# A change to a kernel

A Trainium2 kernel in raw Bass. Each change is traced through the code before it is run; then its result is given, and at the end why.

## The inputs

From the reference program:

~~~python
D_MODEL = 1024
BATCH = 1
SEQ = 1024
DEPTH = 1
PLE_DIM = 256
EPS = 1e-6
N_HEADS = 8
QK_NOPE = 64
QK_ROPE = 32
QK_HEAD = QK_NOPE + QK_ROPE
V_HEAD = 64
Q_LORA = 256
KV_LORA = 128
ROPE_THETA = 10000.0
Q_BLOCK = 128
ATTN_WIDTH = N_HEADS * V_HEAD
POOL_WINDOWS = (2, 4, 8, 16)
POOL_GROUPS = 4
POOL_WIDTH = 512
POOL_GROUP_DIM = POOL_WIDTH // POOL_GROUPS
N_EXPERTS = 32
TOP_K = 4
D_EXPERT = 1024
SWIGLU_ALPHA = 1.702
SWIGLU_LIMIT = 7.0
EXPERT_BLOCK = 128
IN_SPLITS = (Q_LORA, Q_LORA + KV_LORA, Q_LORA + KV_LORA + QK_ROPE,
             Q_LORA + KV_LORA + QK_ROPE + POOL_WIDTH)
IN_PROJ_WIDTH = Q_LORA + KV_LORA + QK_ROPE + POOL_WIDTH + 2 * D_MODEL
kernel_name = "hybrid_mla_pool_moe_ple_block"
~~~

The reference program's inputs, by name, type and shape:

~~~text
x: float32 [1, 1024, 1024]
p: float32 [1, 1, 1024, 256]
positions: int32 [1, 1024]
g_mix: float32 [1, 1024]
w_in: float32 [1, 1024, 2976]
g_q_lat: float32 [1, 256]
w_q_b: float32 [1, 256, 768]
g_kv_lat: float32 [1, 128]
w_kv_b: float32 [1, 128, 1024]
g_q_head: float32 [1, 96]
g_k_nope: float32 [1, 64]
g_k_rope: float32 [1, 32]
w_pool: float32 [1, 4, 128, 128]
pool_scale: float32 [1, 512]
w_attn_out: float32 [1, 512, 1024]
w_pool_out: float32 [1, 512, 1024]
w_o: float32 [1, 1024, 1024]
g_ffn: float32 [1, 1024]
w_router: float32 [1, 1024, 32]
b_router: float32 [1, 32]
w_gate_up: float32 [1, 32, 1024, 2048]
b_gate_up: float32 [1, 32, 2048]
w_down: float32 [1, 32, 1024, 1024]
b_down: float32 [1, 32, 1024]
g_ple: float32 [1, 1024]
w_ple_gate: float32 [1, 1024, 1024]
w_ple: float32 [1, 256, 1024]
~~~

## The kernel

This version passes the check below. Parts that the changes do not touch are left out, as marked.

~~~python
from contextlib import ExitStack
import numpy as np
import concourse.bass as bass
from concourse import mybir
ALU = mybir.AluOpType
ACT = mybir.ActivationFunctionType
AX = mybir.AxisListType
F32 = mybir.dt.float32
BF16 = mybir.dt.bfloat16
I32 = mybir.dt.int32
U32 = mybir.dt.uint32
P = 128
# ... lines 13 to 19 left out
BANK = 512
# ... lines 21 to 42 left out
def view(arena, start, *dims):
    flat = arena[:, start:start + int(np.prod(dims))]
    if len(dims) == 1:
        return flat
    names = "abc"[:len(dims)]
    return flat.rearrange(
        f"p ({' '.join(names)}) -> p {' '.join(names)}", **{n: d for n, d in zip(names, dims)})
def build(nc, x, p, positions, g_mix, w_in, g_q_lat, w_q_b, g_kv_lat, w_kv_b, g_q_head, g_k_nope,
          g_k_rope, w_pool, pool_scale, w_attn_out, w_pool_out, w_o, g_ffn, w_router, b_router,
          w_gate_up, b_gate_up, w_down, b_down, g_ple, w_ple_gate, w_ple, out):
    S, D = x.shape[1:]
    T = S // P
    K = D // P
    QL, KL = g_q_lat.shape[1], g_kv_lat.shape[1]
    HD = g_q_head.shape[1]
    NOPE, ROPE = g_k_nope.shape[1], g_k_rope.shape[1]
    HALF = ROPE // 2
    H = w_q_b.shape[2] // HD
    V = w_kv_b.shape[2] // H - NOPE
    LAT = QL + KL + ROPE
    G, C = w_pool.shape[1:3]
    POOL = G * C
    GATE_A = LAT + POOL
    GATE_P = GATE_A + D
    E = w_router.shape[2]
    FF = w_down.shape[2]
    KF = FF // P
    PLE = p.shape[3]
    KP = PLE // P
    AW = H * V
    KA, KO = AW // P, POOL // P
# ... lines 74 to 77 left out
    w_in, w_q_b, w_kv_b, w_attn_out, w_pool_out, w_o = (
# ... lines 79 to 85 left out
    with ExitStack() as top:
        def sb(name, shape, dt=F32, ctx=top):
            return ctx.enter_context(nc.sbuf_tensor(name, shape, dt))
        arena_w = sb("arena_w", [P, 3 * 8192])
        arena_h = sb("arena_h", [P, 8192])
        arena_m = sb("arena_m", [P, 8192])
        arena_a = sb("arena_a", [P, 8192])
# ... lines 93 to 100 left out
        bias_gu = sb("bias_gu", [P, E * 2 * KF])
        bias_dn = sb("bias_dn", [P, E * K])
        banks = [top.enter_context(nc.psum_tensor(f"bank{i}", [P, BANK], F32)) for i in range(8)]
        always = top.enter_context(nc.semaphore("always"))
        def wait_value(eng, sem, value):
            if not isinstance(value, int):
                value = eng.to_reg(value)
                eng.wait_ge(always, 1)
            eng.wait_ge(sem, value)
        hT = view(arena_h, 0, K, S)
        mT = view(arena_m, 0, K, S)
        attnT = view(arena_a, 0, KA, S)
        mixedT = view(arena_a, KA * S, KO, S)
        q_full = view(arena_w, 0, T, H, HD)
# ... lines 115 to 120 stand in the diff
            sems = {}
            def sem(n):
                if n not in sems:
                    sems[n] = ctx.enter_context(nc.semaphore(f"{name}_{n}"))
                return sems[n]
# ... lines 126 to 128 left out
        def front():
            ctx, sem = stage("front")
            PAD = POOL_WINDOWS[-1]
            with ctx:
# ... lines 133 to 142 left out
                q_tmp = view(arena_m, 1408, H, HD)
# ... lines 144 to 158 left out
                pooled = sb("f_pooled", [P, G * P], ctx=ctx)[:, :].rearrange("p (g t) -> p g t", g=G)
# ... lines 160 to 169 left out
                w_lat = view(arena_w, spare_w, K, LAT)
                w_q = view(arena_w, spare_w + K * LAT, 2, H * HD)
                w_kv = view(arena_w, spare_w + K * LAT + 2 * H * HD, H * (NOPE + V))
# ... lines 173 to 180 stand in the diff
                with nc.Block() as block:
                    @block.sync
                    def _(sp):
                        sp.dma_start(xt[0], x2d[0:P, :]).then_inc(sem("x0"), 16)
                        sp.dma_start(gain_row[:, :], g_mix[0].partition_broadcast(P)).then_inc(sem("gain"), 16)
                        for h in (0, 1):
                            rows = slice(h * D // 2, (h + 1) * D // 2)
                            sp.dma_start(w_lat[:, 4 * h:4 * h + 4, :], w_in[rows, 0:LAT].rearrange("(k p) n -> p k n", p=P)).then_inc(sem(f"w_lat{h}"), 16)
                        sp.dma_start(xt[1], x2d[P:2 * P, :]).then_inc(sem("x1"), 16)
                        for g in (0, 1):
                            sp.dma_start(w_u[g], w_in[:, LAT + g * C:LAT + (g + 1) * C].rearrange("(k p) n -> p k n", p=P)).then_inc(sem("w_u01"), 16)
                        sp.dma_start(w_q, w_q_b.rearrange("(k p) n -> p k n", p=P)).then_inc(sem("w_q"), 16)
                        sp.dma_start(w_kv, w_kv_b).then_inc(sem("w_kv"), 16)
                        for g in (2, 3):
                            sp.dma_start(w_u[g], w_in[:, LAT + g * C:LAT + (g + 1) * C].rearrange("(k p) n -> p k n", p=P)).then_inc(sem("w_u23"), 16)
                        sp.dma_start(w_mix, w_pool.rearrange("o g c d -> c (o g) d")).then_inc(sem("w_mix"), 16)
# ... lines 197 to 202 stand in the diff
                        pool.memset(ident[:, :], 0.0).then_inc(sem("pc"), 1)
                        pool.iota(iota_e[:, :], pattern=[[1, E]], base=0, channel_multiplier=0,
# ... lines 205 to 228 left out
                        pool.sem_inc(sem("rotated"), 2)
                        def rotate(n, b):
                            wait_value(pool, sem("q_tmp"), n + 1)
# ... lines 232 to 235 left out
                            pool.tensor_tensor(qr, q_tmp[:, :, NOPE:HD],
                                               gq[:, :, NOPE:HD].broadcast_to([P, H, ROPE]), ALU.mult).then_inc(sem("pr"), 1)
# ... lines 238 to 255 left out
                            pool.tensor_tensor(krr, kra, krb, ALU.add).then_inc(sem("pk"), 1)
                            wait_value(pool, sem("pk"), 5 * n + 5)
# ... lines 258 to 263 stand in the diff
                            pe.wait_ge(sem("xn_ready"), n + 1)
                            if n >= 2:
                                pe.wait_ge(sem("latT"), n - 1)
                            if n >= 3:
                                pe.wait_ge(sem("mixed"), n - 2)
                            for k in range(K):
                                t = pe.transpose((TP0, TP1)[k // 4][:, (k % 4) * P:(k % 4 + 1) * P],
                                                 xt[n % 2][:, k * P:(k + 1) * P], ident[:, :])
                            t.then_inc(sem("xT_psum"), 1)
# ... lines 273 to 287 left out
                        def heads(n):
# ... lines 289 to 292 left out
                            else:
                                pe.wait_ge(sem("q_tmp"), n)
# ... lines 295 to 300 left out
                            if n:
                                pe.wait_ge(sem("k_tmp"), n)
                                pe.wait_ge(sem("v_kept"), n)
# ... lines 304 to 306 left out
                        def pool_channels(n, groups):
                            if groups[0] == 0:
                                if n:
                                    pe.wait_ge(sem("u_kept"), n)
                                else:
                                    pe.wait_ge(sem("w_u01"), 32)
                            elif n == 0:
                                pe.wait_ge(sem("w_u23"), 32)
                            for g in groups:
                                for k in range(K):
                                    m = pe.matmul(U[:, g * P:(g + 1) * P], w_u[g][:, k, :], hT[:, k, columns(n)],
                                                  start=(k == 0), stop=(k == K - 1))
                            if groups[-1] == G - 1:
                                m.then_inc(sem("u_psum"), 1)
                        def mix(n):
                            pe.wait_ge(sem("pooled"), n + 1)
                            if n == 0:
                                pe.wait_ge(sem("w_mix"), 16)
                            else:
                                pe.wait_ge(sem("mixed"), n)
                            for g in range(G):
                                m = pe.matmul(MIX[:, g * P:(g + 1) * P], w_mix[:, g, :], pooled[:, g, :], start=True, stop=True)
                            m.then_inc(sem("mix_psum"), 1)
# ... lines 330 to 332 left out
                        for n in range(T - 1):
                            turn(n)
                            if n:
                                pool_channels(n - 1, (0, 1))
                            latents(n)
                            if n:
                                turn_latents(n - 1)
                                pool_channels(n - 1, (2, 3))
                                if n >= 2:
# ... lines 342 to 364 stand in the diff
                            act.wait_ge(sem("reduced"), 2)
                            act.activation(cc[:, :, 0:HALF], red, ACT.Sin).then_inc(sem("angles"), 1)
                            act.activation(cc[:, :, HALF:ROPE], red, ACT.Sin).then_inc(sem("angles"), 1)
                            act.activation(sn[:, :, 0:HALF], ang, ACT.Sin, scale=-1.0).then_inc(sem("angles"), 1)
                            act.activation(sn[:, :, HALF:ROPE], ang, ACT.Sin).then_inc(sem("angles"), 1)
                        def scale(n):
                            b = n % 2
                            act.wait_ge(sem(f"x{b}"), 16 * (n // 2 + 1))
                            act.activation(junk_x, xt[b], ACT.Square, scale=float(D) ** -0.5, accum_out=ms[b]).then_inc(sem("a_ms"), 1)
                            act.wait_ge(sem("a_ms"), n + 1)
                            act.activation(rms[b], ms[b], ACT.Sqrt, bias=eps[:, :]).then_inc(sem("rms"), 1)
                        def turn(n):
                            act.wait_ge(sem("xT_psum"), n + 1)
                            act.activation(hT[:, 0:4, columns(n)], TP0[:, :].rearrange("p (k t) -> p k t", t=P), ACT.Copy).then_inc(sem("hT_act"), 1)
# ... lines 379 to 385 left out
                        def squares(n):
# ... lines 387 to 389 left out
                            for j, bank in enumerate((Q0, Q1)):
                                act.activation(sq_q[:, 4 * j:4 * j + 4, :].rearrange("p h d -> p (h d)"), bank[:, 0:H * HD // 2],
                                               ACT.Square, scale=float(HD) ** -0.5).then_inc(sem("sq"), 1)
                            act.wait_ge(sem("kv_psum"), n + 1)
                            for j, bank in enumerate((KV0, KV1)):
                                kv = bank[:, :].rearrange("p (h d) -> p h d", d=NOPE + V)
                                act.activation(sq_k[:, 4 * j:4 * j + 4, :], kv[:, :, 0:NOPE],
                                               ACT.Square, scale=float(NOPE) ** -0.5).then_inc(sem("sq"), 1)
                        def keep_v(n):
# ... lines 399 to 401 left out
                            m.then_inc(sem("v_kept"), 1)
# ... lines 403 to 405 left out
                        def keep_u(n):
                            act.wait_ge(sem("u_psum"), n + 1)
                            if n >= 2:
                                act.wait_ge(sem("pooled"), n - 1)
                            if n:
                                act.wait_ge(sem("u_kept"), n)
                                act.activation(uT[n % 2][:, :, 0:PAD], uT[1 - n % 2][:, :, P:PAD + P], ACT.Copy)
                            act.activation(uT[n % 2][:, :, PAD:PAD + P], U[:, :].rearrange("p (g t) -> p g t", t=P), ACT.Copy).then_inc(sem("u_kept"), 1)
                        def keep_mix(n):
                            act.wait_ge(sem("mix_psum"), n + 1)
                            if n == 0:
                                act.wait_ge(sem("scale_c"), 16)
                            for g in range(G):
                                m = act.activation(mixedT[:, g, columns(n)], MIX[:, g * P:(g + 1) * P], ACT.Copy, scale=scale_c[:, g:g + 1])
                            m.then_inc(sem("mixed"), 1)
# ... lines 421 to 423 left out
                        for n in range(T):
# ... lines 425 to 427 left out
                            if n + 1 < T:
                                scale(n + 1)
# ... lines 430 to 432 left out
                            if n == 0:
# ... lines 434 to 454 stand in the diff
                        c1 = 6.28125
# ... lines 456 to 488 left out
                        def scale(n):
                            b = n % 2
                            dve.wait_ge(sem("rms"), n + 1)
                            dve.reciprocal(rstd[b], rms[b]).then_inc(sem("v_rstd"), 1)
                            if n == 0:
                                dve.wait_ge(sem("gain"), 16)
                            dve.wait_ge(sem("v_rstd"), n + 1)
                            dve.scalar_tensor_tensor(xt[b], xt[b], rstd[b], gain_row[:, :], ALU.mult, ALU.mult).then_inc(sem("xn_ready"), 1)
                        def turn(n):
                            dve.wait_ge(sem("xT_psum"), n + 1)
                            dve.tensor_copy(hT[:, 4:8, columns(n)], TP1[:, :].rearrange("p (k t) -> p k t", t=P)).then_inc(sem("hT_dve"), 1)
                        def latent(n):
# ... lines 501 to 505 left out
                            dve.wait_ge(sem("rotated"), n + 1)
# ... lines 507 to 509 left out
                            dve.tensor_scalar(latn[b][:, QL:QL + KL], BL[:, QL:QL + KL], rs3[:, 1:2], None, ALU.mult).then_inc(sem("latn"), 1)
# ... lines 511 to 514 left out
                        def heads(n):
# ... lines 516 to 522 left out
                            dve.wait_ge(sem("rotated"), n + 2)
                            dve.wait_ge(sem("v_rsh"), n + 1)
                            for j, bank in enumerate((Q0, Q1)):
                                m = dve.tensor_tensor(q_tmp[:, 4 * j:4 * j + 4, :],
                                                      bank[:, 0:H * HD // 2].rearrange("p (h d) -> p h d", d=HD),
                                                      rsh[:, 4 * j:4 * j + 4].unsqueeze(2).broadcast_to([P, 4, HD]), ALU.mult)
                            m.then_inc(sem("q_tmp"), 1)
                            for j, bank in enumerate((KV0, KV1)):
                                kv = bank[:, :].rearrange("p (h d) -> p h d", d=NOPE + V)
                                m = dve.tensor_tensor(k_tmp[:, 4 * j:4 * j + 4, :], kv[:, :, 0:NOPE],
                                                      rsh[:, H + 4 * j:H + 4 * j + 4].unsqueeze(2).broadcast_to([P, 4, NOPE]), ALU.mult)
                            m.then_inc(sem("k_tmp"), 1)
                        def windows(n):
# ... lines 536 to 541 stand in the diff
                                into, lo = sums[j % 2], 2 * shift - 1
                                dve.tensor_tensor(into[:, j:G, lo:TW], src[:, j:G, lo:TW], src[:, j:G, lo - shift:TW - shift],
                                                  ALU.add).then_inc(sem("sum"), 1)
                                dve.wait_ge(sem("sum"), step + j + 1)
                                src, shift = into, 2 * shift
                            if n:
                                dve.wait_ge(sem("mix_psum"), n)
                            for g, window in enumerate(POOL_WINDOWS):
                                first = PAD + (window if n == 0 else 0)
                                m = dve.scalar_tensor_tensor(pooled[:, g, first - PAD:P], sums[g % 2][:, g, first:TW], 1.0 / window,
                                                             u[:, g, first:TW], ALU.mult, ALU.subtract)
                                if n == 0:
                                    dve.tensor_tensor(pooled[:, g, 0:window], sums[g % 2][:, g, PAD:first], inv_n[:, 0:window],
                                                      ALU.mult).then_inc(sem("edge"), 1)
# ... lines 556 to 563 stand in the diff
                                heads(n - 2)
                            if n + 1 < T:
                                scale(n + 1)
# ... lines 567 to 570 left out
                            latent(n)
                        heads(T - 2)
# ... lines 573 to 581 stand in the diff
                qTh = [view(arena_m, 1024 * b, S) for b in (0, 1)]
# ... lines 583 to 592 stand in the diff
                rtotal = [view(arena_w, base + 4 + b, 1) for b in (0, 1)]
                maskb = sb("a_mask", [P, P], BF16, ctx=ctx)
                identb = sb("a_ident", [P, P], BF16, ctx=ctx)
                SCALE = float(1.0 / np.sqrt(HD))
                score = [banks[0:2], banks[2:4]]
                turn = banks[4:6]
# ... lines 599 to 604 stand in the diff
                            pool.sem_clear(s)
                        pool.memset(maskb[:, :], 0.0).then_inc(sem("c"), 1)
# ... lines 607 to 610 left out
                        def fetch(h, b):
                            if not isinstance(h, int):
                                wait_value(pool, sem("o_psum"), 2 * h - 2)
                            pool.tensor_copy(qst[b], q_full[:, :, bass.ds(h, 1), :].rearrange("p t o d -> p t (o d)"))
# ... lines 615 to 621 stand in the diff
                        return [(src, dst[b], half) for src, dst in ((qst[b], qTh), (kst[b], kTh)) for half in (0, 1)]
                    def is_first(h):
                        return isinstance(h, int) and h == 0
                    def head_loop(eng, start, body):
                        start()
                        body(0, 0, True, 0)
                        with eng.Fori(0, HP - 1) as i:
                            body(2 * i + 1, 1, True, i)
                            body(2 * i + 2, 0, True, i + 1)
                        body(H - 1, 1, False, HP - 1)
# ... lines 632 to 639 stand in the diff
                                    wait_value(pe, sem("qk_kept"), 4 * h + (j - 1))
                                for t in range(4):
                                    m = pe.transpose(turn[half][0:HD, t * P:(t + 1) * P], src[:, 4 * half + t, :], ident[:, :])
                                m.then_inc(sem("qk_psum"), 1)
                        def scores(h, b, s):
                            if s == 0:
                                wait_value(pe, sem("qk_kept"), 4 * h + 4)
                            if not (is_first(h) and s < AHEAD):
# ... lines 648 to 701 left out
                    def _(act):
                        def keep_q(h, b):
                            for j, (src, dst, half) in enumerate(fills(h, b)):
                                wait_value(act, sem("qk_psum"), 4 * h + (j + 1))
                                act.activation(dst[0:HD, half * BANK:(half + 1) * BANK], turn[half][0:HD, :], ACT.Copy).then_inc(sem("qk_kept"), 1)
                        def exps(h, s):
# ... lines 708 to 711 left out
                            if two:
                                act.activation(prob[s % 2][:, 0:BANK], pair[0][:, :], ACT.Exp, bias=negmax[s % 2], scale=SCALE,
                                               accum_out=total[s % 2])
                                act.activation(prob[s % 2][:, BANK:(s + 1) * P], pair[1][:, 0:(s - 3) * P], ACT.Exp, bias=negmax[s % 2],
                                               scale=SCALE, accum_out=total2[s % 2]).then_inc(sem("exps"), 1)
# ... lines 717 to 720 left out
                        def step(h, b, s, more, pair):
# ... lines 722 to 726 left out
                            if s >= 4:
                                act.activation(probT[s % 2][:, 4:s + 1, :].rearrange("p t q -> p (t q)"), turn[1][:, 0:(s - 3) * P],
                                               ACT.Copy).then_inc(sem("probT_kept"), 1)
# ... lines 730 to 733 left out
                            if s == 0 and not is_first(h):
                                keep_out(h - 1, 1 - b, pair if b else pair - 1, 1)
                        def keep_out(h, b, pair, half):
                            wait_value(act, sem("o_psum"), 2 * h + (half + 1))
                            rows = attnT[b * V:(b + 1) * V, bass.ds(pair, 1), :].rearrange("p o s -> p (o s)")
# ... lines 739 to 745 stand in the diff
                        def body(h, b, more, pair):
                            for s in range(T):
# ... lines 748 to 751 left out
                    @block.vector
                    def _(dve):
# ... lines 754 to 769 left out
                        def step(h, b, s, more):
# ... lines 771 to 782 left out
                            elif more:
                                maxes(h + 1, s + AHEAD - T)
                            wait_value(dve, sem("probT_psum"), 12 * h + (sum(1 + (j > 3) for j in range(s)) + 1))
# ... lines 786 to 792 stand in the diff
                            for s in range(T):
                                step(h, b, s, more)
                        head_loop(dve, start, body)
        def merge():
            ctx, sem = stage("merge")
            with ctx:
                WB = 8192
                wga = [view(arena_w, WB + 3072 * b, K, P) for b in (0, 1)]
# ... lines 801 to 803 left out
                sig = [[view(arena_w, WB + 6144 + 512 * (2 * n + j), BANK) for j in (0, 1)] for n in (0, 1)]
                prod = [[view(arena_w, WB + 8192 + 512 * (2 * n + j), BANK) for j in (0, 1)] for n in (0, 1)]
                with nc.Block() as block:
                    @block.sync
                    def _(sp):
                        def columns(lo, c):
                            if isinstance(c, int):
                                return slice(lo + c * P, lo + (c + 1) * P)
                            return bass.ds(c * P + lo, P)
                        def load(c, b):
                            s = sem(f"w{b}")
                            sp.dma_start(wga[b], w_in[:, columns(GATE_A, c)].rearrange("(k p) n -> p k n", p=P)).then_inc(s, 16)
# ... lines 816 to 845 stand in the diff
                        column(K - 1, 1)
                    @block.scalar
# ... lines 848 to 874 stand in the diff
                        column(K - 1, 1)
                    @block.gpsimd
                    def _(pool):
                        def column(c, b):
                            for n in (0, 1):
                                wait_value(pool, sem("psum_read"), 2 * c + (n + 1))
                                pool.tensor_tensor(mT[:, bass.ds(c, 1), n * BANK:(n + 1) * BANK].rearrange("p o s -> p (o s)"),
                                                   prod[n][0], prod[n][1], ALU.add).then_inc(sem("merged"), 1)
                        pair_loop(pool, K, column)
        def route():
            ctx, sem = stage("route")
            with ctx:
# ... lines 887 to 933 left out
                with nc.Block() as block:
                    @block.sync
                    def _(sp):
# ... lines 937 to 943 left out
                        def store(n, b):
# ... lines 945 to 948 left out
                            sp.sem_inc(sem("rows_free"), 1)
                        sp.sem_inc(sem("rows_free"), 2)
# ... lines 951 to 963 left out
                    def _(pool):
# ... lines 965 to 973 left out
                        def fetch(n, b):
                            if not isinstance(n, int):
                                wait_value(pool, sem("x1_psum"), n - 1)
                            pool.tensor_copy(mts[b], mT[:, :, bass.ds(n * P, P)]).then_inc(sem("fetched"), 1)
                        def scatter(n, b):
# ... lines 979 to 985 left out
                            pool.sem_inc(sem("dst_free"), 1)
                        pool.sem_inc(sem("dst_free"), 2)
# ... lines 988 to 1000 left out
                    def _(pe):
                        def project(n, b, between):
                            if isinstance(n, int) and n == 0:
                                tile = mT[:, :, 0:P]
                            else:
                                wait_value(pe, sem("fetched"), n)
# ... lines 1007 to 1040 left out
                    def _(act):
                        def norm(n, b):
                            wait_value(act, sem("x1_sum"), n + 1)
                            act.activation(junk, x1[b], ACT.Square, scale=float(D) ** -0.5, accum_out=ms).then_inc(sem("ms"), 1)
                            wait_value(act, sem("ms"), n + 1)
                            act.activation(rms, ms, ACT.Sqrt, bias=eps[:, :]).then_inc(sem("rms"), 1)
                        def keep(n, b):
                            wait_value(act, sem("h2T_psum"), n + 1)
                            act.activation(h2T[b][:, 0:4, :].rearrange("p k t -> p (k t)"), TB0[:, :], ACT.Copy).then_inc(sem("h2T"), 1)
# ... lines 1050 to 1064 left out
                    def _(dve):
# ... lines 1066 to 1172 left out
        CT = CW // P
# ... lines 1174 to 1177 left out
        w_gu_here = [top.enter_context(nc.semaphore(f"w_gu{c}")) for c in range(CH)]
        w_dn_here = [top.enter_context(nc.semaphore(f"w_dn{c}")) for c in range(D // CW)]
        def load_gate_up(eng, e, c):
            for w, at in ((wg, c * CW), (wu, FF + c * CW)):
                eng.dma_start(w[c], w_gate_up[bass.ds(e, 1)][:, :, at:at + CW].rearrange("o (k p) n -> p (o k) n", p=P)).then_inc(w_gu_here[c], 16)
# ... lines 1183 to 1192 left out
        rows_listed, rows_here, rows_split = (top.enter_context(nc.semaphore(n)) for n in ("rows_listed", "rows_here", "rows_split"))
# ... lines 1194 to 1204 left out
        def experts():
            ctx, sem = stage("ex")
            with ctx:
# ... lines 1208 to 1223 left out
                with nc.Block() as block:
                    @block.sync
                    def _(sp):
                        def load(i):
                            e = field(sp, i, 0, 0, E - 1)
                            for c in range(CH):
                                wait_value(sp, sem("gu_psum"), KF * i + (CT * c + CT - KF))
                                load_gate_up(sp, e, c)
                            for c in range(D // CW):
                                wait_value(sp, sem("dn_psum"), K * i + (CT * c + CT - K))
                                load_down(sp, e, c)
                        sp.wait_ge(rows_here, 32)
                        sp.dma_start(view(arena_h, 0, K, D), w_ple_gate.rearrange("(k p) n -> p k n", p=P)).then_inc(sem("ple"), 16)
                        sp.dma_start(view(arena_m, 4096, KP, D), w_ple.rearrange("(k p) n -> p k n", p=P)).then_inc(sem("ple"), 16)
                        sp.dma_start(gain_row[:, :], g_ple[0].partition_broadcast(P)).then_inc(sem("ple"), 16)
                        with sp.Fori(1, n_items(sp)) as i:
                            load(i)
                        sp.wait_ge(sem("ple"), 48)
                    @block.gpsimd
                    def _(pool):
                        n = n_items(pool)
                        with pool.Fori(0, n) as i:
                            wait_value(pool, sem("x_psum"), 2 * i + 2)
                            gather_rows(pool, field(pool, i + 1, 1, 0, SLOTS - P), i + 1)
                    @block.tensor
                    def _(pe):
# ... lines 1250 to 1261 left out
                        def gate_up(i, width):
                            wait_value(pe, sem("xT_act"), 2 * i + 2)
                            wait_value(pe, sem("xT_dve"), i + 1)
                            for f in range(KF):
                                c, at = f // CT, (f % CT) * P
# ... lines 1267 to 1277 left out
                        def down(i, width):
                            def part(d, k):
                                at = (d % CT) * P
# ... lines 1281 to 1307 left out
                        def turn_y(before, d, rest):
                            wait_value(pe, sem("yT"), before + 1)
                            at = slice((d % 4) * P, (d % 4 + 1) * P)
# ... lines 1311 to 1313 left out
                            pe.transpose(YA[:, at], yT[:, d, :], ident[:, :]).then_inc(sem("y_psum"), 1)
# ... lines 1315 to 1326 left out
                    def _(act):
                        def keep_x(i):
                            wait_value(act, sem("x_psum"), 2 * i + 1)
                            act.activation(xT[:, 0:4, 0:P], TX[:, :].rearrange("p (k t) -> p k t", t=P), ACT.Copy).then_inc(sem("xT_act"), 1)
                            act.activation(xT[:, :, P:WIDTH].rearrange("p (j h) r -> p h j r", h=2),
                                           x_rest[:, 0:2 * P].rearrange("p (h j r) -> p h j r", h=2, r=REST), ACT.Copy).then_inc(sem("xT_act"), 1)
                        n = n_items(act)
                        act.sem_inc(sem("stored"), 48)
                        act.sem_inc(sem("y_kept"), 3)
                        keep_x(0)
                        with act.Fori(0, n) as i:
                            for f in range(KF):
                                wait_value(act, sem("gc"), KF * i + (f + 1))
                                act.activation(sg[f % 2], gc[f % 2], ACT.Sigmoid, scale=SWIGLU_ALPHA).then_inc(sem("sg"), 1)
                            keep_x(i + 1)
                            wait_value(act, sem("stored"), 48 * i + 48)
                            for half in (0, 1):
                                wait_value(act, sem("y_psum"), K * i + (4 * half + 5))
                                at = slice(half * BANK, (half + 1) * BANK)
                                act.activation(y_a[:, at], YA[:, :], ACT.Copy).then_inc(sem("y_kept"), 1)
                            act.activation(y_b.rearrange("p h c -> p (h c)"), YB[:, 0:2 * P], ACT.Copy).then_inc(sem("y_kept"), 1)
# ... lines 1348 to 1355 left out
                    def _(dve):
# ... lines 1357 to 1363 left out
                        with dve.Fori(0, n) as i:
# ... lines 1365 to 1367 left out
                            dve.tensor_copy(bias[:, 2 * KF:2 * KF + K], bias_dn[:, bass.ds(e * K, K)]).then_inc(sem("bias"), 1)
# ... lines 1369 to 1392 left out
        def combine():
            ctx, sem = stage("comb")
            with ctx:
# ... lines 1396 to 1402 left out
                sig, junk = view(arena_w, D * 20, D), view(arena_m, 0, D)
# ... lines 1404 to 1408 left out
                with nc.Block() as block:
                    @block.sync
                    def _(sp):
# ... lines 1412 to 1433 left out
                    def _(pool):
                        def gather(n, b):
                            if not isinstance(n, int):
                                wait_value(pool, sem("summed"), n - 1)
                            pool.tensor_copy(gts[b], gates_all[:, bass.ds(n, 1), :].rearrange("p o k -> p (o k)")).then_inc(sem("dst"), 1)
                            pool.tensor_copy(dst[b], dest_all[:, bass.ds(n, 1), :].rearrange("p o k -> p (o k)")).then_inc(sem("dst"), 1)
                            wait_value(pool, sem("dst"), 2 * n + 2)
                            for j in range(TOP_K):
                                pool.indirect_dma_start(yg[b][j], None, y_dram[0:ROWS, :], bass.IndirectOffsetOnAxis(dst[b][:, j:j + 1], 0)
                                                        ).then_inc(sem(f"y{b}"), 16)
                        gather(0, 0)
                        gather(1, 1)
                        pair_loop(pool, T, gather, first=2)
                    @block.vector
                    def _(dve):
# ... lines 1449 to 1467 left out
                            wait_value(dve, sem("sig"), 2 * n + 2)
# ... lines 1469 to 1481 left out
                    def _(act):
# ... lines 1483 to 1491 left out
                        def gate(n, b):
                            wait_value(act, sem("gate_psum"), n + 1)
                            if isinstance(n, int) and n == T - 1:
                                act.wait_ge(sem("out"), T - 1)
                            for j in (0, 1):
                                act.activation(sig[:, j * BANK:(j + 1) * BANK], gate_bank[j][:, :], ACT.Sigmoid).then_inc(sem("sig"), 1)
# ... lines 1498 to 1502 left out
                    def _(pe):
# ... lines 1504 to 1511 left out
                        def gate(n, b):
                            wait_value(pe, sem("xnT"), 3 * n + 3)
                            if not (isinstance(n, int) and n == 0):
                                wait_value(pe, sem("sig"), 2 * n)
                            for j in (0, 1):
                                for k in range(K):
                                    m = pe.matmul(gate_bank[j][:, :], xnT[b][:, k, :], w_gate[:, k, j * BANK:(j + 1) * BANK],
                                                  start=(k == 0), stop=(k == K - 1))
                            m.then_inc(sem("gate_psum"), 1)
# ... lines 1521 to 1552 left out
~~~

## The check

Each version is built for the chip and then run in the instruction-level simulator with its race detector on. The run must end, and the outputs must be finite and agree with the reference within bounds. A version can fail by a data race, a semaphore race, a deadlock, NaN or inf, wrong values, a read of memory that it has not written, or a refusal by the build. The simulator fills memory that was never written with NaN and refuses most reads of bytes that still belong to an earlier tile.

## Change 1, to the kernel above

~~~diff
--- before.py
+++ after.py
@@ -115,6 +115,13 @@
         k_full = view(arena_w, T * H * HD, T, H, HD)
         v_full = view(arena_w, 2 * T * H * HD, T, H, V)
         spare_w = 2 * T * H * HD + T * H * V
+        head_words = T * (2 * HD + V)
+        qst = [view(arena_w, spare_w + head_words * b, T, HD) for b in (0, 1)]
+        kst = [view(arena_w, spare_w + head_words * b + T * HD, T, HD) for b in (0, 1)]
+        vst = [view(arena_w, spare_w + head_words * b + 2 * T * HD, T, V) for b in (0, 1)]
+        gate_first = [[view(arena_w, spare_w + 6144 + BANK * (2 * n + j), BANK) for j in (0, 1)] for n in (0, 1)]
+        wy_first = [view(arena_w, spare_w + 5120, KA, P), view(arena_w, spare_w + 5632, KO, P)]
+        wy_here = top.enter_context(nc.semaphore("wy_here"))
         front_sems = []
         def stage(name):
             ctx = ExitStack()
@@ -173,8 +180,10 @@
                 junk = view(arena_w, spare_w + 5888, D // 4).bitcast(BF16)
                 junk_x = view(arena_m, 7648, D // 2).bitcast(BF16)
                 b_rows = k_full[:, T - 1, :, :].rearrange("p h d -> p (h d)").rearrange("p (j c) -> p j c", c=P)
+                wg_first = [view(arena_a, D * j, K, P) for j in (0, 1)]
                 TP0, TP1, BL, U, Q0, Q1, KV0, KV1 = banks
                 BT, MIX = TP0, TP1
+                GATES = ((TP0, Q0), (BL, Q1))
                 n_bias = (E * 2 * KF + E * K) // P
                 def columns(n):
                     return slice(n * P, (n + 1) * P)
@@ -197,6 +206,9 @@
                         for n in range(2, T):
                             sp.wait_ge(sem("xT_psum"), n - 1)
                             sp.dma_start(xt[n % 2], x2d[n * P:(n + 1) * P, :]).then_inc(sem(f"x{n % 2}"), 16)
+                        sp.wait_ge(sem("xT_psum"), T)
+                        for j, at in enumerate((GATE_A, GATE_P)):
+                            sp.dma_start(wg_first[j], w_in[:, at:at + P].rearrange("(k p) n -> p k n", p=P)).then_inc(sem("w_gates"), 16)
                     @block.gpsimd
                     def _(pool):
                         pool.memset(eps[:, :], EPS).then_inc(always, 1)
@@ -258,6 +270,8 @@
                             pool.tensor_copy(k_full[:, bass.ds(n, 1), :, NOPE:HD].rearrange("p o h d -> p (o h) d"),
                                              krr.unsqueeze(1).broadcast_to([P, H, ROPE])).then_inc(sem("rotated"), 1)
                         pair_loop(pool, T, rotate)
+                        pool.wait_ge(sem("v_kept"), T)
+                        pool.tensor_copy(vst[0], v_full[:, :, 0, :])
                     @block.tensor
                     def _(pe):
                         def turn(n):
@@ -342,23 +356,39 @@
                                     mix(n - 2)
                                 heads(n - 1)
                         turn(T - 1)
-                        pool_channels(T - 2, (0, 1))
+                        pool_channels(T - 2, (0,))
                         latents(T - 1)
                         turn_latents(T - 2)
-                        mix(T - 3)
+                        pool_channels(T - 2, (1,))
                         heads(T - 2)
-                        pool_channels(T - 2, (2, 3))
                         turn_latents(T - 1)
                         pe.wait_ge(sem("biases"), 32)
-                        pe.wait_ge(sem("mixed"), T - 2)
+                        pe.wait_ge(sem("mixed"), T - 3)
                         for j in range(n_bias):
                             t = pe.transpose((BL, MIX)[j // 4][:, (j % 4) * P:(j % 4 + 1) * P], b_rows[:, j, :], ident[:, :])
                         t.then_inc(sem("bias_psum"), 1)
                         heads(T - 1)
+                        pool_channels(T - 2, (2, 3))
+                        pe.wait_ge(sem("bias_dn"), 1)
+                        mix(T - 3)
                         pool_channels(T - 1, (0, 1, 2, 3))
-                        pe.wait_ge(sem("bias_dn"), 1)
+                        def gates(n, j):
+                            if n == 0 and j == 0:
+                                pe.wait_ge(sem("w_gates"), 32)
+                            if j == 1:
+                                pe.wait_ge(sem("q_tmp"), T)
+                            elif n == 1:
+                                pe.wait_ge(sem("bias_gu"), 1)
+                            for k in range(K):
+                                m = pe.matmul(GATES[n][j][:, :], wg_first[j][:, k, :], hT[:, k, n * BANK:(n + 1) * BANK],
+                                              start=(k == 0), stop=(k == K - 1))
+                            m.then_inc(sem("gates_psum"), 1)
+                        gates(0, 0)
                         mix(T - 2)
+                        gates(1, 0)
+                        gates(0, 1)
                         mix(T - 1)
+                        gates(1, 1)
                     @block.scalar
                     def _(act):
                         def tables():
@@ -434,21 +464,31 @@
                                 tables()
                             elif n < T - 1:
                                 keep_u(n - 1)
-                            if n >= 2:
-                                keep_mix(n - 2)
+                                if n >= 2:
+                                    keep_mix(n - 2)
                             if n:
                                 squares(n - 1)
                         keep_v(T - 2)
-                        keep_u(T - 2)
                         head_norms(T - 2)
                         act.wait_ge(sem("bias_psum"), 1)
-                        act.activation(bias_gu[:, :], BL[:, :], ACT.Copy)
+                        act.activation(bias_gu[:, :], BL[:, :], ACT.Copy).then_inc(sem("bias_gu"), 1)
                         squares(T - 1)
                         keep_v(T - 1)
                         head_norms(T - 1)
+                        keep_u(T - 2)
+                        keep_mix(T - 3)
                         keep_u(T - 1)
+                        act.wait_ge(sem("rotated"), T + 2)
+                        act.activation(kst[0], k_full[:, :, 0, :], ACT.Copy)
+                        def gate(n, j, order):
+                            act.wait_ge(sem("gates_psum"), order)
+                            act.activation(gate_first[n][j], GATES[n][j][:, :], ACT.Sigmoid)
+                        gate(0, 0, 1)
                         keep_mix(T - 2)
+                        gate(1, 0, 2)
+                        gate(0, 1, 3)
                         keep_mix(T - 1)
+                        gate(1, 1, 4)
                     @block.vector
                     def _(dve):
                         two_pi = 2.0 * np.pi
@@ -536,6 +576,8 @@
                             dve.wait_ge(sem("u_kept"), n + 1)
                             if n == 0:
                                 dve.wait_ge(sem("consts"), 1 + PAD)
+                            else:
+                                dve.wait_ge(sem("pooled"), n)
                             u, step = uT[n % 2], 4 * n
                             src, shift = u, 1
                             for j in range(G):
@@ -556,8 +598,8 @@
                                     dve.wait_ge(sem("edge"), g + 1)
                                     m = dve.tensor_tensor(pooled[:, g, 0:window], pooled[:, g, 0:window], u[:, g, PAD:first], ALU.subtract)
                             m.then_inc(sem("pooled"), 1)
+                        scale(0)
                         angles()
-                        scale(0)
                         for n in range(T):
                             turn(n)
                             if n >= 2:
@@ -573,9 +615,11 @@
                         latent_turned(T - 1)
                         dve.wait_ge(sem("bias_psum"), 1)
                         dve.tensor_copy(bias_dn[:, :], MIX[:, 0:E * K]).then_inc(sem("bias_dn"), 1)
+                        heads(T - 1)
                         windows(T - 2)
-                        heads(T - 1)
                         windows(T - 1)
+                        dve.wait_ge(sem("rotated"), T + 2)
+                        dve.tensor_copy(qst[0], q_full[:, :, 0, :])
         def attend():
             ctx, sem = stage("att")
             with ctx:
@@ -583,10 +627,6 @@
                 kTh = [view(arena_m, 2048 + 1024 * b, S) for b in (0, 1)]
                 prob = [view(arena_m, 4096 + 1024 * b, S) for b in (0, 1)]
                 probT = [view(arena_m, 6144 + 1024 * b, T, P) for b in (0, 1)]
-                head_words = T * (2 * HD + V)
-                qst = [view(arena_w, spare_w + head_words * b, T, HD) for b in (0, 1)]
-                kst = [view(arena_w, spare_w + head_words * b + T * HD, T, HD) for b in (0, 1)]
-                vst = [view(arena_w, spare_w + head_words * b + 2 * T * HD, T, V) for b in (0, 1)]
                 base = spare_w + 2 * head_words
                 negmax = [view(arena_w, base + b, 1) for b in (0, 1)]
                 total = [view(arena_w, base + 2 + b, 1) for b in (0, 1)]
@@ -599,6 +639,10 @@
                 obank = banks[6:8]
                 AHEAD = 2
                 with nc.Block() as block:
+                    @block.sync
+                    def _(sp):
+                        for w, source in zip(wy_first, (w_attn_out, w_pool_out)):
+                            sp.dma_start(w, source[:, 0:P].rearrange("(k p) n -> p k n", p=P)).then_inc(wy_here, 16)
                     @block.gpsimd
                     def _(pool):
                         for s in front_sems[0].values():
@@ -615,7 +659,7 @@
                             pool.tensor_copy(kst[b], k_full[:, :, bass.ds(h, 1), :].rearrange("p t o d -> p t (o d)"))
                             pool.tensor_copy(vst[b], v_full[:, :, bass.ds(h, 1), :].rearrange("p t o d -> p t (o d)")
                                              ).then_inc(sem("fetched"), 1)
-                        pool.tensor_copy(vst[0], v_full[:, :, 0, :]).then_inc(sem("fetched"), 1)
+                        pool.sem_inc(sem("fetched"), 1)
                         fetch(1, 1)
                         pair_loop(pool, H, fetch, first=2)
                     def fills(h, b):
@@ -632,8 +676,6 @@
                     @block.tensor
                     def _(pe):
                         def turn_head(h, b):
-                            if is_first(h):
-                                pe.wait_ge(sem("fetched_0"), 2)
                             wait_value(pe, sem("fetched"), h + 1)
                             for j, (src, dst, half) in enumerate(fills(h, b)):
                                 if j >= 2:
@@ -739,7 +781,6 @@
                             act.activation(rows[:, half * BANK:(half + 1) * BANK], obank[half][b * V:(b + 1) * V, :],
                                            ACT.Copy)
                         def start():
-                            act.activation(kst[0], k_full[:, :, 0, :], ACT.Copy).then_inc(sem("fetched_0"), 1)
                             keep_q(0, 0)
                             exps(0, 0)
                             exps(0, 1)
@@ -786,7 +827,6 @@
                             n = min(s + 1, 4)
                             dve.tensor_copy(probT[s % 2][:, 0:n, :].rearrange("p t q -> p (t q)"), turn[0][:, 0:n * P]).then_inc(sem("probT_kept"), 1)
                         def start():
-                            dve.tensor_copy(qst[0], q_full[:, :, 0, :]).then_inc(sem("fetched_0"), 1)
                             maxes(0, 0)
                             maxes(0, 1)
                         def body(h, b, more, pair):
@@ -816,30 +856,34 @@
                             sp.dma_start(wgp[b], w_in[:, columns(GATE_P, c)].rearrange("(k p) n -> p k n", p=P)).then_inc(s, 16)
                             sp.dma_start(wya[b], w_attn_out[:, columns(0, c)].rearrange("(k p) n -> p k n", p=P)).then_inc(s, 16)
                             sp.dma_start(wyp[b], w_pool_out[:, columns(0, c)].rearrange("(k p) n -> p k n", p=P)).then_inc(s, 16)
-                        load(0, 0)
                         load(1, 1)
+                        load(2, 0)
                         sp.dma_start(view(arena_w, 0, K, D), w_o.rearrange("(k p) n -> p k n", p=P)).then_inc(sem("w_o"), 16)
-                        with sp.Fori(1, K // 2) as i:
-                            for b in (0, 1):
-                                wait_value(sp, sem("psum_full"), 4 * i + (2 * b - 2))
-                                load(2 * i + b, b)
+                        for c in range(3, K):
+                            sp.wait_ge(sem("psum_full"), 2 * c - 2)
+                            load(c, c % 2)
                         sp.wait_ge(sem("w_o"), 16)
                     @block.tensor
                     def _(pe):
                         def column(c, b):
-                            wait_value(pe, sem(f"w{b}"), 32 * c + (64 - 32 * b))
+                            wait_value(pe, sem(f"w{b}"), 32 * c + 32 * b)
                             for n in (0, 1):
                                 ga, gp, ya, yp = banks[4 * n:4 * n + 4]
                                 half = slice(n * BANK, (n + 1) * BANK)
-                                if not (isinstance(c, int) and c == 0):
-                                    wait_value(pe, sem("psum_read"), 2 * c + (n - 1))
+                                wait_value(pe, sem("psum_read"), 2 * c + (n - 1))
                                 for bank, w, src, kk in ((ga, wga, hT, K), (gp, wgp, hT, K), (ya, wya, attnT, KA), (yp, wyp, mixedT, KO)):
                                     for k in range(kk):
                                         m = pe.matmul(bank[:, :], w[b][:, k, :], src[:, k, half], start=(k == 0), stop=(k == kk - 1))
                                     if bank is gp:
                                         m.then_inc(sem("gates_psum"), 1)
                                 m.then_inc(sem("psum_full"), 1)
-                        column(0, 0)
+                        pe.wait_ge(wy_here, 32)
+                        for n in (0, 1):
+                            for j, (src, kk) in enumerate(((attnT, KA), (mixedT, KO))):
+                                for k in range(kk):
+                                    m = pe.matmul(banks[4 * n + 2 + j][:, :], wy_first[j][:, k, :], src[:, k, n * BANK:(n + 1) * BANK],
+                                                  start=(k == 0), stop=(k == kk - 1))
+                            m.then_inc(sem("psum_full"), 1)
                         with pe.Fori(0, K // 2 - 1) as i:
                             column(2 * i + 1, 1)
                             column(2 * i + 2, 0)
@@ -848,27 +892,28 @@
                     def _(act):
                         def column(c, b):
                             for n in (0, 1):
-                                wait_value(act, sem("gates_psum"), 2 * c + (n + 1))
-                                if not (isinstance(c, int) and c == 0):
-                                    wait_value(act, sem("psum_read"), 2 * c + (n - 1))
+                                wait_value(act, sem("gates_psum"), 2 * c + (n - 1))
+                                wait_value(act, sem("psum_read"), 2 * c + (n - 1))
                                 for j in (0, 1):
                                     act.activation(sig[n][j], banks[4 * n + j][:, :], ACT.Sigmoid).then_inc(sem("sig"), 1)
-                        column(0, 0)
                         with act.Fori(0, K // 2 - 1) as i:
                             column(2 * i + 1, 1)
                             column(2 * i + 2, 0)
                         column(K - 1, 1)
                     @block.vector
                     def _(dve):
+                        def multiply(n, gate):
+                            dve.tensor_tensor(prod[n][0], banks[4 * n + 2][:, :], gate[n][0], ALU.mult)
+                            dve.tensor_tensor(prod[n][1], banks[4 * n + 3][:, :], gate[n][1], ALU.mult).then_inc(sem("psum_read"), 1)
                         def column(c, b):
                             for n in (0, 1):
                                 wait_value(dve, sem("psum_full"), 2 * c + (n + 1))
-                                wait_value(dve, sem("sig"), 4 * c + (2 * n + 2))
-                                if not (isinstance(c, int) and c == 0):
-                                    wait_value(dve, sem("merged"), 2 * c + (n - 1))
-                                dve.tensor_tensor(prod[n][0], banks[4 * n + 2][:, :], sig[n][0], ALU.mult)
-                                dve.tensor_tensor(prod[n][1], banks[4 * n + 3][:, :], sig[n][1], ALU.mult).then_inc(sem("psum_read"), 1)
-                        column(0, 0)
+                                wait_value(dve, sem("sig"), 4 * c + (2 * n - 2))
+                                wait_value(dve, sem("merged"), 2 * c + (n - 1))
+                                multiply(n, sig)
+                        for n in (0, 1):
+                            dve.wait_ge(sem("psum_full"), n + 1)
+                            multiply(n, gate_first)
                         with dve.Fori(0, K // 2 - 1) as i:
                             column(2 * i + 1, 1)
                             column(2 * i + 2, 0)
~~~

### Trace

1. Hunks in order.
   - Head staging views move to the top, with `gate_first`, `wy_first` and `wy_here`.
   - Front gains `wg_first` in `arena_a` and `GATES` over TP0, Q0, BL, Q1.
   - Sync loads `wg_first`, counted on `w_gates`.
   - Pool copies `vst[0]`.
   - The PE tail is reordered and `gates` added.
   - `keep_mix` goes under the `elif`; the ACT tail gets `kst[0]` and four sigmoids.
   - `windows` waits on `pooled`; `scale(0)` goes before `angles`.
   - The DVE tail is reordered and copies `qst[0]`.
   - Attend loses its view definitions and `fetched_0`, and gains a sync block.
   - Merge drops column 0's gates and shifts its counts.

2. Space. T=8, H=8, HD=96, V=64, so `spare_w` = 6144+6144+4096 = 16384 of 24576 words. `head_words` = 2048. Relative to `spare_w`, qst[0] is 0..768, kst[0] 768..1536, vst[0] 1536..2048, set 1 is 2048..4096, and `negmax`, `total` and `rtotal` are 4096..4102. `wy_first` is 5120..6144 and `gate_first` 6144..8192, ending exactly at the arena. Nothing printed overlaps.

3. Do the early head copies hit live weights? `w_lat` is 8*416 = 3328 words from `spare_w`, so all three copies land in it. Its last reader is `latents(7)`. Pool waits `v_kept` 8, which follows `kv_psum` 8 from PE `heads(7)`, and matmuls complete in order. ACT and DVE wait `rotated` T+2 = 10: two initial increments plus eight rotates, the last after q_tmp 8. Both the old readers and the new sources are covered.

4. `wg_first` takes `arena_a` 0..2048 after `sp.wait_ge(sem("xT_psum"), T)`. Who owned it? The views of `xt` and `w_u` are left out. `mixedT` begins at 4096, clear of it. The wait is the right one if `xt` lives there, since the last transposes have then read `xt`. If `w_u` lived there it would be wrong. The room left by printed views (4096 words of `arena_a` and 2048 of spare) equals `xt` plus four `w_u`, which agrees with either placing. This stays open. `gate_first` is written after gates_psum 1, which follows `pool_channels(7)` on PE, so `w_u` or `xt` there would be dead.

5. PE tail, banks. `MIX` is TP1. Bias transposes write BL and TP1 after `mixed` T-3 = 5, meaning keep_mix(4) is done. The last mix issued before this point is mix(4), at n=6 of the loop, so 5 is the right count. mix(5) now follows `bias_dn` 1, so DVE has read TP1.

6. `pool_channels(6, (0,))` waits `u_kept` 6: keep_u(5) runs on ACT at n=6. Groups 1 and then 2,3 follow, and only the last increments `u_psum` to 7. Each group finishes its accumulation before another starts in U, so the cleared written-bits harm nothing.

7. Trace for a cycle. ACT at n=7 runs no keep_u or keep_mix, then squares(6), keep_v(6), head_norms(6), bias copy, squares(7), keep_v(7), head_norms(7). PE supplies heads(6), turn_latents(7), bias, heads(7), needing from DVE only the loop, heads(6) and latent_turned(7). DVE then does heads(7), and its windows(6) waits u_kept 7 and mix_psum 6. PE issues pool_channels(6,(2,3)) (u_psum 7), then mix(5) (pooled 6, mixed 5), giving mix_psum 6. ACT keep_u(6) gives u_kept 7 and keep_mix(5) gives mixed 6. PE pool_channels(7) waits u_kept 7 and gives u_psum 8; keep_u(7) needs pooled 6. Windows(5) belongs to unseen loop lines, but the old tail also started at windows(6).

8. Then gates(0,0) needs w_gates 32, mix(6) needs pooled 7 and mixed 6, and mix(7) needs pooled 8 and mixed 7. ACT runs kst (rotated 10, no need of later PE work), gate 1, keep_mix(6), gates 2 and 3, keep_mix(7), gate 4. PE order is (0,0), mix 6, (1,0), (0,1), mix 7, (1,1), and ACT's order numbers 1,2,3,4 match it. No cycle. All keep_mix 0..4, 5, 6, 7 are present exactly once.

9. Banks of the gates. TP0 was last written by turn_latents(7), and heads(7) consumes its copied result. BL waits on `bias_gu`, incremented on the reading activation. Q0 and Q1 wait q_tmp 8; DVE's heads(7) waits `v_rsh`, which rests on ACT's squares of the same banks. No engine pair meets in a bank on the printed lines. The internal waits of `heads` are partly left out.

10. `scale(0)` before `angles()`. ACT's `tables` waits `reduced`, but it is called inside n=0, while `rms` 1 comes from scale(0); the lines just before the loop are left out. Could earlier turn(0) writes to hT meet the angles' scratch? That placement is left out too. `v_rstd` counts do not move. In `windows`, `pooled` n is this queue's own earlier increment, so it always arrives.

11. Attend. `pool.sem_inc(sem("fetched"), 1)` stands for head 0, whose copies precede the block boundary; fetch(1,1) brings 2 only on its copy's completion. `fetched_0` disappears with both increments and its wait. Sync writes 5120..6144, used by nothing printed in attend; two DMAs make `wy_here` 32, and merge waits for the full 32. The source slices give k=4, n=128, matching both views.

12. Merge space. Weights use 8192..14336, sig 14336..16384, prod 16384..18432 and w_o 0..8192. `wy_first` starts at 21504 and `gate_first` at 22528, both untouched.

13. Merge counts. Loads c=1 and c=2 use fresh buffers; c=3 waits psum_full 4, which is columns 0 and 1; c=7 waits 12, columns 0..5. PE waits w1 64 at c=1, w0 64 at c=2, w1 128 at c=3, w1 256 at c=7: four loads of 64 each. gates_psum at c=1, n=0 is 1 and the wait is 2-1 = 1; at c=7, n=1 it is 14 = 14. sig at c=1, n=0 is 2 = 4-2; at c=7, n=1 it is 28 = 28+0. psum_read 2c+n-1 frees the same half of column c-1. psum_full keeps two per column. Pool's psum_read 2c+n+1 still counts column 0.

14. Column 0 values. Banks 2,3 and 6,7 hold attnT and mixedT products; `gate_first[n][j]` holds sigmoid of GATE_A or GATE_P for half n, written before two block boundaries. `multiply` takes one PSUM input and one SBUF input, which is legal on VectorE. The factors pair correctly.

15. Weighing. Every count and printed bank order closes. The riskiest access is the `wg_first` load over `arena_a` 0..2048, closed by `sp.wait_ge(sem("xT_psum"), T)` provided `xt` lies there; next is the scratch of `angles`. Neither shows a fault in printed lines, so the forecast is a pass.

Verdict before the run: it passes the check (chance of passing: 82 in 100).

### Result

The version passed the check. It also gave the right result on a Trainium2 chip.

## Why change 1 passed

A near version failed with a data race:

~~~text
RaceCondition: Single-core race (core 0)
WRITE(arena_m) without proper synchronization with prior op READ(arena_m) which is DVE instruction #199, but this WRITE is only synchronized with DVE instructions through #198.
Prior Instruction I-1617 : DVE TensorScalarPtr wait:S[front_mix_psum]>=6 out=[dt.float32@f_pooled_set:[[512, 128], [1, 128]]] in=[dt.float32@arena_m_set+6512:[[8192, 128], [1, 128]], 0.5, dt.float32@arena_m_set+5360:[[8192, 128], [1, 128]]] op0=AluOpType.mult reverse0=False op1=AluOpType.subtract reverse1=False apply_transpose=False is_tensor_scalar_addr=False is_scalar_tensor_tensor=True is_tensor_tensor_scan=False negate_second_output=False 
[cut]
~~~

From that version to this one:

~~~diff
--- before.py
+++ after.py
@@ -577,4 +577,6 @@
                             if n == 0:
                                 dve.wait_ge(sem("consts"), 1 + PAD)
+                            else:
+                                dve.wait_ge(sem("pooled"), n)
                             u, step = uT[n % 2], 4 * n
                             src, shift = u, 1
~~~

The easiest place to break is the DVE tail. The change moves `heads(T - 1)` ahead, so `windows(T - 2)` and `windows(T - 1)` run back to back. The first ends by reading `sums` and `u` into `pooled`; the second begins by writing `sums[0]`. Its wait on `u_kept` 8 proves nothing about those reads, because `keep_u(7)` needs only `pooled` 6.

The new `dve.wait_ge(sem("pooled"), n)` closes this. At n = 7 it waits for the increment on the last instruction of `windows(6)`.

The near version lacks only that wait. Its message names a read with `wait:S[front_mix_psum]>=6` and factor 0.5, which is window 2 of `windows(6)`. The write is not printed; likely it is the first sum of `windows(7)`. Synchronisation "through #198" fits the last wait on `sum`, 24 + 4 = 28, which stops just before read #199.

In the kernel before the change, `heads(T - 1)` stood between the two, and its `v_rsh` wait likely supplied the order; the line that increments it is left out.

The rule comes from the message: program order on DVE does not satisfy the detector for a write after a read. Whether the near version would go wrong on the chip was not run.

The trace in hindsight. The forecast was right, but the trace missed the place that mattered. Step 10 treated the new wait only as one that "always arrives" and never asked what it orders; step 7 checked the moved windows for a cycle, not for reuse of `sums`. Step 2 is false in "Nothing printed overlaps": front's `w_kv` covers 4864..5888 of the spare area and `junk` 5888..6144, so both overlap `wy_first` at 5120..6144, and `w_q` at 3328..4864 overlaps head set 1 and the statistics. The `wy_first` overlap is harmless, since `wy_first` is loaded in attend, after front. Steps 4, 9, 10 rested on left-out lines. The pass settles, for the detector, the `wg_first` placement, the bank reuse by the gates and the early `scale(0)`. The recounted merge values in step 13 hold.

To carry over. When a reorder makes two calls of one routine adjacent on an engine, check which completed wait orders the first call's last scratch reads before the second call's first write. The removed neighbour may have supplied it.
